# Second attention layer: softmax row-shift path reworked to one packed transpose, a negated staging tile and SBUF-to-SBUF DMAs

A Trainium2 kernel in raw Bass, reviewed for correctness before it was run.

## The reference

~~~python
import jax, jax.numpy as jnp
from jax import lax
import numpy as np
D_MODEL = 1024
BATCH = 1
SEQ = 2048
DEPTH = 2
N_META = 16
BLOCK = 128
ROPE_THETA = 10000.0
NORM_EPS = 1e-6
NEG_INF = -1e30
A_HEADS = 16
A_KV_HEADS = 2
A_HEAD_DIM = D_MODEL // A_HEADS
A_GROUP = A_HEADS // A_KV_HEADS
A_WINDOW = 128
A_Q_W = A_HEADS * A_HEAD_DIM
A_KV_W = A_KV_HEADS * A_HEAD_DIM
A_QKV = A_Q_W + 2 * A_KV_W
B_HEADS = 16
B_NOPE = 64
B_ROPE = 32
B_V = 64
B_Q_RANK = D_MODEL // 4
B_KV_RANK = D_MODEL // 8
B_IN = B_Q_RANK + B_KV_RANK + B_ROPE
N_GROUPS = 4
EXPERTS_PER_GROUP = 8
N_EXPERTS = N_GROUPS * EXPERTS_PER_GROUP
TOP_K = 2
D_EXPERT = D_MODEL // 4
MOE_BLOCK = 128
N_A_LAYERS = (DEPTH + 1) // 2
N_B_LAYERS = DEPTH // 2
kernel_name = "hybrid_swa_sink_mla_hier_moe_meta"
def rms_norm(x, g):
    xf = x.astype(jnp.float32)
    y = xf * lax.rsqrt(jnp.mean(xf * xf, axis=-1, keepdims=True) + NORM_EPS)
    return (y * g.astype(jnp.float32)).astype(x.dtype)
def rope_tables(length, dim):
    inv_freq = 1.0 / (ROPE_THETA ** (jnp.arange(0, dim, 2, dtype=jnp.float32) / dim))
    ang = jnp.arange(length, dtype=jnp.float32)[:, None] * inv_freq[None, :]
    return jnp.cos(ang), jnp.sin(ang)
def apply_rope(x, cos, sin):
    half = x.shape[-1] // 2
    xf = x.astype(jnp.float32)
    x1, x2 = xf[..., :half], xf[..., half:]
    return jnp.concatenate([x1 * cos - x2 * sin, x2 * cos + x1 * sin], axis=-1).astype(x.dtype)
def sink_softmax(s, sink):
    m = jnp.maximum(jnp.max(s, axis=-1, keepdims=True), sink)
    p = jnp.exp(s - m)
    return p / (jnp.sum(p, axis=-1, keepdims=True) + jnp.exp(sink - m))
def swa_sink_attention(h, w_qkv, b_qkv, sinks, w_o, b_o):
    B, L, _ = h.shape
    n_blk = (L - N_META) // BLOCK
    qkv = h @ w_qkv + b_qkv
    q = qkv[..., :A_Q_W].reshape(B, L, A_KV_HEADS, A_GROUP, A_HEAD_DIM)
    k = qkv[..., A_Q_W:A_Q_W + A_KV_W].reshape(B, L, A_KV_HEADS, A_HEAD_DIM)
    v = qkv[..., A_Q_W + A_KV_W:].reshape(B, L, A_KV_HEADS, A_HEAD_DIM)
    cos, sin = rope_tables(L, A_HEAD_DIM)
    q = apply_rope(q, cos[:, None, None], sin[:, None, None]) * (A_HEAD_DIM ** -0.5)
    k = apply_rope(k, cos[:, None], sin[:, None])
    sink = sinks.astype(jnp.float32).reshape(A_KV_HEADS, A_GROUP, 1, 1)
    qm, km, vm = q[:, :N_META], k[:, :N_META], v[:, :N_META]
    causal_m = jnp.tril(jnp.ones((N_META, N_META), dtype=bool))
    s_m = jnp.einsum('bqkgd,bskd->bkgqs', qm, km).astype(jnp.float32)
    p_m = sink_softmax(jnp.where(causal_m, s_m, NEG_INF), sink).astype(v.dtype)
    o_m = jnp.einsum('bkgqs,bskd->bqkgd', p_m, vm).reshape(B, N_META, A_Q_W)
    qr = q[:, N_META:].reshape(B, n_blk, BLOCK, A_KV_HEADS, A_GROUP, A_HEAD_DIM)
    kr = k[:, N_META:].reshape(B, n_blk, BLOCK, A_KV_HEADS, A_HEAD_DIM)
    vr = v[:, N_META:].reshape(B, n_blk, BLOCK, A_KV_HEADS, A_HEAD_DIM)
    def band(t, t_meta):
        prev = jnp.concatenate([jnp.zeros_like(t[:, :1]), t[:, :-1]], axis=1)
        meta = jnp.broadcast_to(t_meta[:, None], (B, n_blk) + t_meta.shape[1:])
        return jnp.concatenate([meta, prev, t], axis=2)
    kb, vb = band(kr, km), band(vr, vm)
    i = jnp.arange(BLOCK)[:, None]
    j = jnp.arange(BLOCK)[None, :]
    blk = jnp.arange(n_blk)[:, None, None]
    prev_ok = ((BLOCK + i - j) < A_WINDOW)[None] & (blk > 0)
    cur_ok = ((j <= i) & ((i - j) < A_WINDOW))[None]
    mask = jnp.concatenate([
        jnp.ones((n_blk, BLOCK, N_META), dtype=bool),
        jnp.broadcast_to(prev_ok, (n_blk, BLOCK, BLOCK)),
        jnp.broadcast_to(cur_ok, (n_blk, BLOCK, BLOCK))], axis=-1)
    s = jnp.einsum('bnqkgd,bnskd->bnkgqs', qr, kb).astype(jnp.float32)
    p = sink_softmax(jnp.where(mask[:, None, None], s, NEG_INF), sink).astype(v.dtype)
    o_r = jnp.einsum('bnkgqs,bnskd->bnqkgd', p, vb).reshape(B, n_blk * BLOCK, A_Q_W)
    o = jnp.concatenate([o_m, o_r], axis=1)
    return o @ w_o + b_o
def mla_attention(h, w_in, q_norm, kv_norm, w_uq, w_ukv, w_o):
    B, L, _ = h.shape
    n_blk = (L - N_META) // BLOCK
    c = h @ w_in
    c_q = c[..., :B_Q_RANK]
    c_kv = c[..., B_Q_RANK:B_Q_RANK + B_KV_RANK]
    k_pe = c[..., B_Q_RANK + B_KV_RANK:]
    q = (rms_norm(c_q, q_norm) @ w_uq).reshape(B, L, B_HEADS, B_NOPE + B_ROPE)
    kv = (rms_norm(c_kv, kv_norm) @ w_ukv).reshape(B, L, B_HEADS, B_NOPE + B_V)
    q_nope, q_pe = q[..., :B_NOPE], q[..., B_NOPE:]
    k_nope, v = kv[..., :B_NOPE], kv[..., B_NOPE:]
    cos, sin = rope_tables(L, B_ROPE)
    scale = (B_NOPE + B_ROPE) ** -0.5
    q_nope = q_nope * scale
    q_pe = apply_rope(q_pe, cos[:, None], sin[:, None]) * scale
    k_pe = apply_rope(k_pe, cos, sin)
    causal_m = jnp.tril(jnp.ones((N_META, N_META), dtype=bool))
    s_m = (jnp.einsum('bqhd,bshd->bhqs', q_nope[:, :N_META], k_nope[:, :N_META])
           + jnp.einsum('bqhd,bsd->bhqs', q_pe[:, :N_META], k_pe[:, :N_META])).astype(jnp.float32)
    p_m = jax.nn.softmax(jnp.where(causal_m, s_m, NEG_INF), axis=-1).astype(v.dtype)
    o_m = jnp.einsum('bhqs,bshd->bqhd', p_m, v[:, :N_META]).reshape(B, N_META, B_HEADS * B_V)
    qn_blocks = q_nope[:, N_META:].reshape(B, n_blk, BLOCK, B_HEADS, B_NOPE).transpose(1, 0, 2, 3, 4)
    qp_blocks = q_pe[:, N_META:].reshape(B, n_blk, BLOCK, B_HEADS, B_ROPE).transpose(1, 0, 2, 3, 4)
    k_pos = jnp.arange(L)
    def attend_block(args):
        qn, qp, b = args
        q_pos = N_META + b * BLOCK + jnp.arange(BLOCK)
        s = (jnp.einsum('bqhd,bshd->bhqs', qn, k_nope)
             + jnp.einsum('bqhd,bsd->bhqs', qp, k_pe)).astype(jnp.float32)
        s = jnp.where(k_pos[None, :] <= q_pos[:, None], s, NEG_INF)
        p = jax.nn.softmax(s, axis=-1).astype(v.dtype)
        return jnp.einsum('bhqs,bshd->bqhd', p, v)
    o_r = lax.map(attend_block, (qn_blocks, qp_blocks, jnp.arange(n_blk)))
    o_r = o_r.transpose(1, 0, 2, 3, 4).reshape(B, n_blk * BLOCK, B_HEADS * B_V)
    o = jnp.concatenate([o_m, o_r], axis=1)
    return o @ w_o
def hierarchical_moe(h, w_group, b_group, w_router, b_router, w_gate, w_up, w_down):
    B, L, D = h.shape
    T = B * L
    x = h.reshape(T, D)
    g_prob = jax.nn.softmax((x @ w_group).astype(jnp.float32) + b_group.astype(jnp.float32), axis=-1)
    g_p, g_idx = lax.top_k(g_prob, 1)
    e_logits = ((x @ w_router).astype(jnp.float32) + b_router.astype(jnp.float32)).reshape(T, N_GROUPS, EXPERTS_PER_GROUP)
    e_logits = jnp.take_along_axis(e_logits, g_idx[:, :, None], axis=1)[:, 0]
    e_prob = jax.nn.softmax(e_logits, axis=-1)
    e_p, e_idx = lax.top_k(e_prob, TOP_K)
    weights = g_p * e_p / jnp.sum(e_p, axis=-1, keepdims=True)
    expert_ids = g_idx * EXPERTS_PER_GROUP + e_idx
    n_slots = T * TOP_K
    slot_expert = expert_ids.reshape(-1)
    slot_token = jnp.repeat(jnp.arange(T), TOP_K)
    slot_weight = weights.reshape(-1)
    order = jnp.argsort(slot_expert)
    se, st, sw = slot_expert[order], slot_token[order], slot_weight[order]
    counts = jnp.bincount(slot_expert, length=N_EXPERTS)
    starts = jnp.cumsum(counts) - counts
    padded = (counts + MOE_BLOCK - 1) // MOE_BLOCK * MOE_BLOCK
    pends = jnp.cumsum(padded)
    pstarts = pends - padded
    dest = pstarts[se] + jnp.arange(n_slots) - starts[se]
    n_blocks = -(-(n_slots + N_EXPERTS * (MOE_BLOCK - 1)) // MOE_BLOCK)
    buf = jnp.zeros((n_blocks * MOE_BLOCK, D), x.dtype).at[dest].set(x[st])
    block_expert = jnp.minimum(jnp.searchsorted(pends, jnp.arange(n_blocks) * MOE_BLOCK, side='right'), N_EXPERTS - 1)
    def expert_block(args):
        xb, e = args
        return (jax.nn.silu(xb @ w_gate[e]) * (xb @ w_up[e])) @ w_down[e]
    y_buf = lax.map(expert_block, (buf.reshape(n_blocks, MOE_BLOCK, D), block_expert)).reshape(-1, D)
    y = jax.ops.segment_sum(y_buf[dest] * sw[:, None].astype(y_buf.dtype), st, num_segments=T)
    return y.reshape(B, L, D)
def setup_inputs(seed: int = 0) -> dict:
    key = jax.random.key(seed)
    ks = iter(jax.random.split(key, 32))
    f32 = jnp.float32
    def nrm(shape):
        return jax.random.normal(next(ks), shape, f32)
    def dense(shape, fan_in):
        return nrm(shape) * (fan_in ** -0.5)
    def gain(shape):
        return 1.0 + 0.02 * nrm(shape)
    return {
        "x": nrm((BATCH, SEQ, D_MODEL)),
        "meta_tokens": nrm((N_META, D_MODEL)),
        "attn_norm": gain((DEPTH, D_MODEL)),
        "ffn_norm": gain((DEPTH, D_MODEL)),
        "final_norm": gain((D_MODEL,)),
        "a_w_qkv": dense((N_A_LAYERS, D_MODEL, A_QKV), D_MODEL),
        "a_b_qkv": 0.02 * nrm((N_A_LAYERS, A_QKV)),
        "a_sinks": 0.5 * nrm((N_A_LAYERS, A_HEADS)),
        "a_w_o": dense((N_A_LAYERS, A_Q_W, D_MODEL), A_Q_W),
        "a_b_o": 0.02 * nrm((N_A_LAYERS, D_MODEL)),
        "b_w_in": dense((N_B_LAYERS, D_MODEL, B_IN), D_MODEL),
        "b_q_norm": gain((N_B_LAYERS, B_Q_RANK)),
        "b_kv_norm": gain((N_B_LAYERS, B_KV_RANK)),
        "b_w_uq": dense((N_B_LAYERS, B_Q_RANK, B_HEADS * (B_NOPE + B_ROPE)), B_Q_RANK),
        "b_w_ukv": dense((N_B_LAYERS, B_KV_RANK, B_HEADS * (B_NOPE + B_V)), B_KV_RANK),
        "b_w_o": dense((N_B_LAYERS, B_HEADS * B_V, D_MODEL), B_HEADS * B_V),
        "moe_w_group": dense((DEPTH, D_MODEL, N_GROUPS), D_MODEL),
        "moe_b_group": 0.01 * nrm((DEPTH, N_GROUPS)),
        "moe_w_router": dense((DEPTH, D_MODEL, N_EXPERTS), D_MODEL),
        "moe_b_router": 0.01 * nrm((DEPTH, N_EXPERTS)),
        "moe_w_gate": dense((DEPTH, N_EXPERTS, D_MODEL, D_EXPERT), D_MODEL),
        "moe_w_up": dense((DEPTH, N_EXPERTS, D_MODEL, D_EXPERT), D_MODEL),
        "moe_w_down": dense((DEPTH, N_EXPERTS, D_EXPERT, D_MODEL), D_EXPERT),
    }
def reference(x, meta_tokens, attn_norm, ffn_norm, final_norm,
              a_w_qkv, a_b_qkv, a_sinks, a_w_o, a_b_o,
              b_w_in, b_q_norm, b_kv_norm, b_w_uq, b_w_ukv, b_w_o,
              moe_w_group, moe_b_group, moe_w_router, moe_b_router,
              moe_w_gate, moe_w_up, moe_w_down):
    B = x.shape[0]
    meta = jnp.broadcast_to(meta_tokens[None].astype(x.dtype), (B, N_META, D_MODEL))
    h = jnp.concatenate([meta, x], axis=1)
    for i in range(DEPTH):
        hn = rms_norm(h, attn_norm[i])
        if i % 2 == 0:
            j = i // 2
            mix = swa_sink_attention(hn, a_w_qkv[j], a_b_qkv[j], a_sinks[j], a_w_o[j], a_b_o[j])
        else:
            j = i // 2
            mix = mla_attention(hn, b_w_in[j], b_q_norm[j], b_kv_norm[j], b_w_uq[j], b_w_ukv[j], b_w_o[j])
        h = h + mix
        h = h + hierarchical_moe(rms_norm(h, ffn_norm[i]), moe_w_group[i], moe_b_group[i],
                                 moe_w_router[i], moe_b_router[i],
                                 moe_w_gate[i], moe_w_up[i], moe_w_down[i])
    return rms_norm(h, final_norm)[:, N_META:]
_drawn_inputs = setup_inputs
def setup_inputs(seed=0):
    import zlib
    import numpy as np
    out = dict(_drawn_inputs(seed))
    spreads = {}
    factors = {'final_norm': 2.877,
     'a_sinks': 6.854,
     'b_q_norm': 5.696,
     'b_kv_norm': 6.176,
     'moe_b_group': 3.599}
    for name, (base, spread) in spreads.items():
        noise = np.random.default_rng([zlib.crc32(name.encode()), seed]).standard_normal(out[name].shape)
        drawn = base * np.exp(spread * noise) if base else spread * noise
        out[name] = __import__('jax').numpy.asarray(drawn.astype(out[name].dtype))
    for name, factor in factors.items():
        out[name] = (out[name] * factor).astype(out[name].dtype)
    return out
~~~

## The kernel before

This version passed the check below.

Parts that the change does not touch are left out, as marked.

~~~python
import math
from contextlib import ExitStack
import concourse.bass as bass
import numpy as np
from concourse import mybir
F32 = mybir.dt.float32
F32R = mybir.dt.float32r
BF16 = mybir.dt.bfloat16
I32 = mybir.dt.int32
U32 = mybir.dt.uint32
ALU = mybir.AluOpType
ACT = mybir.ActivationFunctionType
AX = mybir.AxisListType
P = 128
D = 1024
DC = D // P
SEQ = 2048
META = 16
NT = 1 + SEQ // P
ROWS = NT * P
EPS = 1e-6
MASKED = -1e30
HEADS, HD = 16, 64
QW, KVW = HEADS * HD, 2 * HD
QKV = QW + 2 * KVW
BAND = META + 2 * P
A_SCALE = HD ** -0.5
QR, KVR, ROPE = D // 4, D // 8, 32
B_IN = QR + KVR + ROPE
QD = HD + ROPE
B_SCALE = QD ** -0.5
KEYS = META + SEQ
GROUPS, PER, EXPERTS = 4, 8, 32
FE = D // 4
FC = FE // P
CAP = 160
OVER = -(-(KEYS - CAP) // P)
STRIDE = CAP + OVER * P
SLOTS = EXPERTS * STRIDE + 2 * P
TC = [(0, P), (P, CAP - P)]
EARLY = 10
BEYOND = 2 * KEYS // P
# ... lines 43 to 78 left out
class Space:
# ... lines 80 to 85 left out
    def sb(self, name, shape, dt=F32):
        return self.ctx.enter_context(self.nc.sbuf_tensor(f"{self.tag}_{name}", shape, dt))
    def ps(self, name, shape, dt=F32):
        return self.ctx.enter_context(self.nc.psum_tensor(f"{self.tag}_{name}", shape, dt))
    def sem(self, name):
        self.taken.append(self.nc.alloc_semaphore(f"{self.tag}_{name}"))
# ... lines 92 to 102 left out
def attention_a(nc, io, dram):
    with ExitStack() as ctx:
        s = Space(nc, ctx, "aa")
        PAIRS = HEADS // 2
        NP = NT * PAIRS
        NH = NP // 4
        GW = [512, 512, QKV - 1024]
# ... lines 110 to 145 left out
        NS = len(staged)
        PRJ = s.ps("PRJ", [P, 512])
        S = s.ps("S", [P, 2, 2, 512])
        PT = s.ps("PT", [P, 2, 512])
        O = s.ps("O", [P, 512])
# ... lines 151 to 181 left out
        NCONST = 3
# ... lines 183 to 188 left out
        with nc.Block() as block:
            @block.sync
            def _(sp):
                sp.dma_start(ident[:, :], io["ident"]).then_inc(early, 16)
                sp.dma_start(gcol[:, :], io["gain_a"]).then_inc(early, 16)
                def load_x(n):
# ... lines 195 to 236 left out
            def _(pool):
# ... lines 238 to 264 left out
                def scale(H):
# ... lines 266 to 269 left out
                    for c in range(2):
                        band = heads[:, 4 * c:4 * c + 4, META:BAND]
                        nc.gpsimd.tensor_tensor(band, band, by[:, 4 * c:4 * c + 4].unsqueeze(2).to_broadcast([P, 4, 2 * P]), ALU.mult).then_inc(scaled, 1)
                    nc.gpsimd.tensor_tensor(pmeta[:, H % 2, :].rearrange("p (h k) -> p h k", k=META), heads[:, :, 0:META],
                                            by.unsqueeze(2).to_broadcast([P, 8, META]), ALU.mult).then_inc(scaled, 1)
                    pool.drain()
                for n in range(NT):
# ... lines 277 to 299 left out
            def _(act):
# ... lines 301 to 313 left out
                def raise_q(n, b):
                    act.wait_ge(flipped_qk, 3 * n + 1 + b)
                    if n >= 2:
                        act.wait_ge(scored, PAIRS * (n - 1))
                    nc.scalar.copy(q_hi[:, n % 2, 4 * b:4 * b + 4, :].rearrange("p c t -> p (c t)"), PRJ[:, :]).then_inc(qk_high, 1)
                def raise_k(n):
                    act.wait_ge(flipped_qk, 3 * n + 3)
# ... lines 321 to 377 left out
            def _(dve):
# ... lines 379 to 394 left out
                def lower_q(n, b):
                    dve.wait_ge(qk_high, 3 * n + 1 + b)
                    nc.vector.tensor_tensor(q_lo[:, n % 2, 4 * b:4 * b + 4, :].rearrange("p c t -> p (c t)"), PRJ[:, :],
                                            q_hi[:, n % 2, 4 * b:4 * b + 4, :].rearrange("p c t -> p (c t)").bitcast(F32), ALU.subtract).then_inc(qk_low, 1)
                def lower_k(n):
                    dve.wait_ge(qk_high, 3 * n + 3)
# ... lines 401 to 482 left out
            def _(pe):
# ... lines 484 to 520 left out
                def flip_k(n):
                    pe.wait_ge(roped, 2 * n + 2)
                    pe.wait_ge(qk_low, 3 * n + 2)
                    nc.tensor.transpose(PRJ[:, 0:P], qr[:, QW:], ident[:, :]).then_inc(flipped_qk, 1)
                def job(p, k):
                    if k < 2 and live(p + 2):
# ... lines 527 to 536 left out
                for q in range(NP + 7):
# ... lines 538 to 552 left out
                    if 0 <= u < NP:
# ... lines 554 to 563 left out
                        if i == 3:
                            pe.wait_ge(scaled, 3 * H + 3)
                            pe.wait_ge(copied_dve, 3 * H + 2)
                            nc.tensor.transpose(PT[:, 0, 0:P], pmeta[:, H % 2, :], ident[:, :]).then_inc(flipped, 1)
                    u = q - 7
                    if 0 <= u < NP:
# ... lines 570 to 592 left out
def project_and_route(nc, io, dram, keep, layer):
    with ExitStack() as ctx:
        s = Space(nc, ctx, f"pr{layer}")
        first = layer == 0
        NL = GROUPS + EXPERTS
        skip = 0 if first else 1
        T = NT - skip
# ... lines 600 to 650 left out
        PR = s.ps("PR", [P, 2, 512])
        TX = s.ps("TX", [P, 2, 512])
        LG = s.ps("LG", [P, 512])
        RK = s.ps("RK", [P, 512])
        consts = s.sem("consts")
        early = s.sem("early")
        NEARLY = 3 if first else 2
        w_in = s.sems("w_in", 4)
        w_high, w_split = s.sem("w_high"), s.sem("w_split")
        NCLEAR = 4 if first else 1
# ... lines 661 to 687 left out
        with nc.Block() as block:
            @block.sync
            def _(sp):
# ... lines 691 to 729 left out
                def step(i):
                    if i.turn is None and i.c == 0:
# ... lines 732 to 737 left out
                        sp.dma_start(gain[:, :], bcast(io["ffn_norm"][layer, :], D)).then_inc(early, 16)
                        sp.dma_start(ident[:, :], io["ident"]).then_inc(early, 16)
                    j = i.back(1)
                    if i.back(-1).live(T):
# ... lines 742 to 1004 left out
def experts(nc, io, dram, keep, layer):
    with ExitStack() as ctx:
        s = Space(nc, ctx, f"ex{layer}")
        REST = CAP - P
        QN = P // REST
# ... lines 1010 to 1035 left out
        T = s.ps("T", [P, 2, 512])
        G = s.ps("G", [P, 2, 512])
        U = s.ps("U", [P, 2, 512])
        Y = s.ps("Y", [P, 2, 512])
# ... lines 1040 to 1065 left out
        with nc.Block() as block:
            @block.sync
            def _(sp):
# ... lines 1069 to 1074 left out
                def step(e):
                    if e.c == 0 and e.turn is None:
                        slots_of(e)
                        sp.dma_start(quarter[:, :], io["quarter"]).then_inc(early, 16)
                        sp.dma_start(ident[:, :], io["ident"]).then_inc(consts, 16)
                        slots_of(e.back(-1))
                        sp.dma_start(index[:, :], io["iota"][0:1, :]).then_inc(consts, 16)
# ... lines 1082 to 1162 left out
            def _(dve):
# ... lines 1164 to 1184 left out
                def list_beyond(k):
# ... lines 1186 to 1202 left out
                    if k == 7:
                        nc.vector.reduce_sum(whose[:, :], grid[:, :, :], AX.X)
                    if k == 8:
                        nc.vector.tensor_tensor(grid[:, :, :], grid[:, :, :], across(blocks[:, :], BEYOND, EXPERTS), ALU.mult)
                    if k == 9:
                        nc.vector.reduce_sum(ahead[:, :], grid[:, :, :], AX.X)
                        nc.vector.tensor_scalar(whose[:, :], whose[:, :], float(EXPERTS - 1), None, ALU.min)
                    if k == 10:
# ... lines 1211 to 1253 left out
            def _(pe):
                pe.wait_ge(consts, 32)
                def step(e):
                    if e.live(EXPERTS):
                        pe.wait_ge(x_in[e.slot4], (e.uses4 + 1) * 16)
                        for b in range(2):
# ... lines 1260 to 1263 left out
                            for c in range(4 * b, 4 * b + 4):
                                last = nc.tensor.transpose(T[:, (b + e.c) % 2, P * (c % 4):P * (c % 4) + P], x[:, e.slot4, P * c:P * c + P], ident[:, :])
                            last.then_inc(flipped, 1)
                        pe.wait_ge(x_act, e.count(2, 1))
                        pe.wait_ge(xr_in[e.slot4], (e.uses4 + 1) * 16)
                        for k in range(DC // QN):
                            last = nc.tensor.transpose(T[:, e.c % 2, P * k:P * k + P], xr[:, e.slot4, P * k:P * k + P], ident[:, :])
                        last.then_inc(flipped, 1)
                    f = e.back(1)
# ... lines 1273 to 1285 left out
                    if g.live(EXPERTS):
                        pe.wait_ge(d_split, g.count(1, 1))
                        pe.wait_ge(h_ready, g.count(1, 1))
                        for b in range(2):
                            if g.after(1):
                                pe.wait_ge(y_act if b else y_dve, g.count(2 if b else 1, 0))
                            for k in range(FC):
                                hi, lo = h_hi[:, g.slot, k, :], h_lo[:, g.slot, k, :]
                                w = slice(512 * b, 512 * b + 512)
                                to = Y[:, (b + g.c) % 2, :]
                                nc.tensor.matmul(to, hi, wd_hi[:, k, w], start=(k == 0), stop=False)
# ... lines 1297 to 1306 left out
def combine_and_project_b(nc, io, dram, keep):
    with ExitStack() as ctx:
        s = Space(nc, ctx, "pb")
        win = s.sb("win", [P, DC, B_IN])
        wuq = s.sb("wuq", [P, QR // P, HEADS * QD])
        wuk = s.sb("wuk", [P, HEADS * HD])
        wuv = s.sb("wuv", [P, HEADS * HD])
        win_hi, win_lo = s.sb("win_hi", [P, DC, B_IN], F32R), s.sb("win_lo", [P, DC, B_IN], F32R)
        wuq_hi, wuq_lo = s.sb("wuq_hi", [P, QR // P, HEADS * QD], F32R), s.sb("wuq_lo", [P, QR // P, HEADS * QD], F32R)
        wuv_hi, wuv_lo = s.sb("wuv_hi", [P, HEADS * HD], F32R), s.sb("wuv_lo", [P, HEADS * HD], F32R)
        gain = s.sb("gain", [P, D])
        gq = s.sb("gq", [P, QR])
        gkv = s.sb("gkv", [P, KVR])
        ident = s.sb("ident", [P, P])
        half = s.sb("half", [P, 2])
        h = s.sb("h", [P, 2, D])
# ... lines 1323 to 1337 left out
        kpeT = s.sb("kpeT", [ROPE, 2, P])
        q = s.sb("q", [P, 2, HEADS * QD])
        qrot = s.sb("qrot", [P, HEADS, ROPE])
        qT = s.sb("qT", [QD, 2, HEADS, P])
        kT = s.sb("kT", [P, 2, DC, P])
        v = s.sb("v", [P, 2, HEADS * HD])
        B = s.ps("B", [P, 8, 512])
# ... lines 1345 to 1373 left out
        def columns(i):
            if i.turn is None:
                return slice(0, META) if i.c == 0 else slice(META + (i.c - 1) * P, META + i.c * P)
            return bass.ds(i.n * P - (P - META), P)
        with nc.Block() as block:
            @block.sync
            def _(sp):
# ... lines 1381 to 1391 left out
                sp.dma_start(gain[:, :], bcast(io["attn_norm"][1, :], D)).then_inc(gain_in, 16)
                sp.dma_start(ident[:, :], io["ident"]).then_inc(ident_in, 16)
                for cc in range(0, DC, 4):
                    sp.dma_start(win[:, cc:cc + 4, :], io["b_w_in"][0].rearrange("(c p) n -> p c n", p=P)[:, cc:cc + 4, :]).then_inc(win_in[cc // 4], 16)
# ... lines 1396 to 1446 left out
            def _(pool):
                nc.gpsimd.memset(half[:, :], -0.5)
                pool.drain()
                def rope(x, rot, out, i, n):
                    t = cs[:, i.slot4, :]
                    e = ROPE // 2
                    cos, nsin, sin = (t[:, a:b].unsqueeze(1).to_broadcast([P, n, b - a]) for a, b in
                                      ((0, ROPE), (ROPE, ROPE + e), (ROPE + e, 2 * ROPE)))
                    nc.gpsimd.tensor_tensor(rot[:, :, 0:e], x[:, :, e:ROPE], nsin, ALU.mult)
# ... lines 1456 to 1460 left out
                def step(i):
                    k = i.back(2)
                    if k.live():
                        pool.wait_ge(q_act, k.count(2, 2))
                        pool.wait_ge(q_dve, k.count(1, 1))
                        x = q[:, k.slot, :].rearrange("p (h d) -> p h d", d=QD)[:, :, HD:QD]
                        rope(x, qrot[:, :, :], x, k, HEADS)
                        pool.drain().then_inc(roped, 1)
# ... lines 1469 to 1491 left out
            def _(act):
# ... lines 1493 to 1502 left out
                def step(i):
# ... lines 1504 to 1540 left out
                    if k.live():
                        for a in (0, 2):
                            act.wait_ge(qflipped, k.count(4, a + 1))
                            if a == 0 and k.after(2):
                                act.wait_ge(q_out[k.slot], k.uses * 16)
                            nc.scalar.copy(qT[:, k.slot, 4 * a:4 * a + 4, :].rearrange("p c t -> p (c t)"), B[0:QD, 4 + a, :]).then_inc(qT_act, 1)
                    if j.live():
                        for a in (0, 2):
# ... lines 1549 to 1552 left out
            def _(dve):
# ... lines 1554 to 1582 left out
                def step(i):
# ... lines 1584 to 1613 left out
                    if k.live():
                        for a in (1, 3):
                            dve.wait_ge(qflipped, k.count(4, a + 1))
                            if a == 1 and k.after(2):
                                dve.wait_ge(q_out[k.slot], k.uses * 16)
                            nc.vector.tensor_copy(qT[:, k.slot, 4 * a:4 * a + 4, :].rearrange("p c t -> p (c t)"), B[0:QD, 4 + a, :]).then_inc(qT_dve, 1)
                    if i.live():
                        if i.turn is None and i.c == 0:
# ... lines 1622 to 1635 left out
            def _(pe):
# ... lines 1637 to 1641 left out
                def step(i):
                    j, k = i.back(1), i.back(2)
                    if i.live():
                        pe.wait_ge(xn_ready, i.count(1, 1))
                        for b in range(2):
                            if i.after(2):
                                pe.wait_ge(q_dve if b else q_act, k.count(1 if b else 2, 1))
                            for cc in range(4 * b, 4 * b + 4):
                                last = nc.tensor.transpose(B[:, b, P * (cc % 4):P * (cc % 4) + P], xn[:, P * cc:P * cc + P], ident[:, :])
                            last.then_inc(flipped, 1)
                    if j.live():
# ... lines 1653 to 1663 left out
                        for b in range(2):
                            if j.after(2):
                                pe.wait_ge(qT_dve if b else qT_act, j.back(2).count(2, 2))
                            w = slice(512 * b, 512 * b + 512)
                            three(B[:, 6 + b, :], cT_hi[:, 2, :], cT_lo[:, 2, :], wuv_hi[:, w], wuv_lo[:, w], True, True).then_inc(vp, 1)
                    if i.live():
# ... lines 1670 to 1677 left out
                    if k.live():
                        pe.wait_ge(roped, k.count(1, 1))
                        for a in range(4):
# ... lines 1681 to 1684 left out
                            for hh in range(4):
                                n = 4 * a + hh
                                last = nc.tensor.transpose(B[0:QD, 4 + a, P * hh:P * hh + P], q[:, k.slot, QD * n:QD * n + QD], ident[:, :])
                            last.then_inc(qflipped, 1)
                    if j.live():
                        for b in range(3):
# ... lines 1691 to 1694 left out
                            for cc in range(2):
                                w = slice(512 * b, 512 * b + 512)
                                last = three(B[:, b, :], cT_hi[:, cc, :], cT_lo[:, cc, :], wuq_hi[:, cc, w], wuq_lo[:, cc, w], cc == 0, cc == 1)
                            last.then_inc(qp, 1)
                    if i.live():
# ... lines 1700 to 1703 left out
                        for cc in range(3):
                            nc.tensor.transpose(B[:, 3, P * cc:P * cc + P], cn[:, i.slot, P * cc:P * cc + P], ident[:, :])
                        nc.tensor.transpose(B[0:ROPE, 3, 3 * P:4 * P], kpe[:, i.slot, :], ident[:, :]).then_inc(cflipped, 1)
                over_steps(pe, 0, 2 + NT, 4, NT - 1, step, unroll=4)
def attention_b(nc, io, dram):
    PAIRS = HEADS // 2
    CK = 4
    NG = (NT - 1) // 4
    RING = 6
# ... lines 1713 to 1718 left out
    for p in range(PAIRS):
        for g in range(NG):
            units += [(p, g, b) for b in range(4 * g + 5)]
    NU = len(units)
    PU = NU // PAIRS
# ... lines 1724 to 1726 left out
    for p in range(PAIRS):
        for g in range(NG):
            for t in tiles_of(g):
                scans += [(p, g, t, c) for c in range(len(chunks_of(t)))]
    work = {U: [] for U in range(-1, NU + 8)}
    taken = 0
    for U in range(-1, NU):
        while taken < len(scans) and taken < (6 if U < 0 else min(U + 22, 2 * U + 9)):
# ... lines 1735 to 1737 left out
            if taken == len(scans) or scans[taken][:2] != scan[:2]:
                p, g = scan[:2]
                at = work[U] if U < 0 else work[U + 1]
                at.append(("reduce", p, g))
                at.append(("shift", p, g))
                assert U < 0 or U + 1 < opens[p, g]
    for (p, g), U in closes.items():
        work[U + 4].append(("divide", p, g))
    jobs = [(U, job) for U in range(-1, NU + 8) for job in work[U] if job[0] != "reduce"]
    index = {job: j for j, (U, job) in enumerate(jobs)}
    shifts = [job for U, job in jobs if job[0] == "shift"]
    shift_count = {job[1:]: k + 1 for k, job in enumerate(shifts)}
    with ExitStack() as ctx:
        s = Space(nc, ctx, "ab")
        ident = s.sb("ident", [P, P])
        identb = s.sb("identb", [P, P], BF16)
        mask = s.sb("mask", [P, P], BF16)
        maskT = s.sb("maskT", [P, P], BF16)
        ones = s.sb("ones", [P, HD])
        q_hi, q_lo = s.sb("q_hi", [QD + 1, 2, 2, ROWS], F32R), s.sb("q_lo", [QD, 2, 2, ROWS], F32R)
        k_hi, k_lo = s.sb("k_hi", [QD + 1, 2, 2, KEYS], F32R), s.sb("k_lo", [QD, 2, 2, KEYS], F32R)
        v = s.sb("v", [P, 2, 2, NT, HD])
        pT = s.sb("pT", [P, RING, 2, 512])
        acc = s.sb("acc", [P, 2, 2, 512])
        mx = s.sb("mx", [P, 2, NT, NG + 1])
        m = s.sb("m", [P, 2, NT])
        den = s.sb("den", [P, 2, 512])
        o = s.sb("o", [P, 2, 512])
        S = s.ps("S", [P, 2, 512])
        O = s.ps("O", [P, 2, 512])
        W = s.ps("W", [P, 2, 2, 512])
        consts = s.sem("consts")
        cleared = s.sem("cleared")
        raw_in = s.sems("raw_in", 2)
        first_in = s.sems("first_in", NG)
        v_in = s.sems("v_in", 2)
        high, low = s.sem("high"), s.sem("low")
        filled, emptied = s.sem("filled"), s.sem("emptied")
        m_ready = s.sem("m_ready")
        shifted = s.sem("shifted")
        scored = s.sem("scored")
        exped = s.sem("exped")
        summed = s.sem("summed")
        added = s.sem("added")
        o_ready = s.sem("o_ready")
        o_out = s.sems("o_out", 2)
        def width(U):
            p, g, b = units[U]
            return 512 - max(0, P * (b - 4 * g) - META)
        def depth(U):
            p, g, b = units[U]
            return P if b < 4 * g + 4 else META
        def raw_count(p):
            return 16 * (6 * (p % 2) + 4 * (p // 2))
        def split_piece(p, i):
            g, kind, h = i // 4, i // 2 % 2, i % 2
            if kind == 0:
                cols = slice(P * (4 * g + 1), P * (4 * g + 5))
                return q_hi[0:QD, p % 2, h, cols], q_lo[0:QD, p % 2, h, cols]
            cols = slice(META + 512 * g if g else 0, META + 512 * (g + 1))
            r = QD if p < 2 else HD
            return k_hi[0:r, p % 2, h, cols], k_lo[0:r, p % 2, h, cols]
        with nc.Block() as block:
            @block.sync
            def _(sp):
# ... lines 1803 to 1807 left out
                def load(p):
# ... lines 1809 to 1811 left out
                    for h in range(2):
                        sp.dma_start(k_lo[0:HD, b, h, :].bitcast(F32), dram["kT"][2 * p + h]).then_inc(raw_in[b], 16)
                        if p < 2:
                            sp.dma_start(k_lo[HD:QD, b, h, :].bitcast(F32), dram["kpeT"]).then_inc(raw_in[b], 16)
                        sp.dma_start(q_lo[:, b, h, P:ROWS].bitcast(F32), dram["qT"][2 * p + h][:, P:ROWS]).then_inc(raw_in[b], 16)
                    if p >= 2:
                        sp.wait_ge(summed, PU * (p - 1))
                    load_v(p)
                oT = dram["oT"].rearrange("(n r) d -> r n d", r=P)
                def load_first(g):
                    qs, ks = slice(P * (4 * g + 1), P * (4 * g + 5)), slice(META + 512 * g if g else 0, META + 512 * (g + 1))
                    for h in range(2):
                        sp.dma_start(q_lo[:, 0, h, qs].bitcast(F32), dram["qT"][h][:, qs]).then_inc(first_in[g], 16)
                        sp.dma_start(k_lo[0:HD, 0, h, ks].bitcast(F32), dram["kT"][h][:, ks]).then_inc(first_in[g], 16)
                        sp.dma_start(k_lo[HD:QD, 0, h, ks].bitcast(F32), dram["kpeT"][:, ks]).then_inc(first_in[g], 16)
                load_first(0)
                sp.dma_start(identb[:, :], io["identb"]).then_inc(consts, 16)
                sp.dma_start(mask[:, :], io["mask_b"]).then_inc(consts, 16)
                sp.dma_start(ident[:, :], io["ident"]).then_inc(consts, 16)
                sp.dma_start(maskT[:, :], io["mask_bT"]).then_inc(consts, 16)
                load_first(1)
                load_v(0)
                for g in range(2, NG):
                    load_first(g)
                load(1)
                for U in range(-1, NU + 8):
                    if U >= PU and U % PU == 0 and U // PU + 1 < PAIRS:
                        load(U // PU + 1)
                    for kind, p, *at in work[U]:
                        if kind == "divide":
                            g = at[0]
                            sp.wait_ge(o_ready, NG * p + g + 1)
                            sp.dma_start(oT[:, 4 * g + 1:4 * g + 5, P * p:P * p + P],
                                         o[:, g % 2, :].rearrange("r (n t) -> r n t", t=P)).then_inc(o_out[g % 2], 16)
                for b in range(2):
                    sp.wait_ge(o_out[b], 16 * PAIRS * NG // 2)
            @block.gpsimd
            def _(pool):
                nc.gpsimd.memset(mx[:, :, :, :], -3e38)
                nc.gpsimd.memset(ones[:, :], 1.0)
                pool.drain()
                for b in range(2):
                    for h in range(2):
                        nc.gpsimd.memset(k_hi[QD:QD + 1, b, h, :].bitcast(F32), 1.0)
                    pool.drain().then_inc(cleared, 1)
                def lower(p, i):
                    hi, lo = split_piece(p, i)
                    pool.wait_ge(high, 16 * p + i + 1)
                    nc.gpsimd.tensor_tensor(lo, lo.bitcast(F32), hi.bitcast(F32), ALU.subtract).then_inc(low, 1)
                    pool.drain()
                def add(U):
                    p, g, b = units[U]
                    G, n, r = (NG * p + g) % 2, width(U), depth(U)
                    pool.wait_ge(exped, 2 * U + 2)
                    to = acc[0:r, G, :, 512 - n:512]
                    if U == opens[p, g]:
                        if NG * p + g >= 2:
                            before = (p, g - 2) if g >= 2 else (p - 1, g + 2)
                            pool.wait_ge(filled, index[("divide", *before)] + 1)
                        nc.gpsimd.tensor_copy(to, pT[0:r, U % RING, :, 0:n]).then_inc(added, 1)
                    else:
                        nc.gpsimd.tensor_tensor(to, to, pT[0:r, U % RING, :, 0:n], ALU.add).then_inc(added, 1)
                    pool.drain()
                for i in range(4):
                    lower(0, i)
# ... lines 1877 to 1898 left out
                    if U >= RING:
                        act.wait_ge(summed, U - RING + 1)
                        act.wait_ge(added, U - RING + 1)
                    for h in range(2):
                        act.wait_ge(scored, 2 * U + h + 1)
                        nc.scalar.activation(pT[0:r, U % RING, h, 0:n], S[0:r, h, 0:n], ACT.Exp, scale=B_SCALE).then_inc(exped, 1)
                    if p == 0 and u < 4:
                        for i in range(2):
                            raise_(0, 8 + 2 * u + i)
                    begin = 4 if p else 12
                    if p + 1 < PAIRS and begin <= u < begin + 8:
                        for i in range(2):
                            raise_(p + 1, 2 * (u - begin) + i)
            @block.vector
            def _(dve):
                dve.wait_ge(cleared, 1)
                def scan(j, p, g, t, c):
                    n = chunks_of(t)[c][1]
                    dve.wait_ge(filled, j + 1)
                    nc.vector.reduce_max(mx[:, :, t, c:c + 1].rearrange("p h a -> p (h a)"), W[:, j % 2, :, 0:n], AX.X).then_inc(emptied, 1)
                def reduce(p, g):
                    t0, t1 = 4 * g + 1, 4 * g + 5
                    dve.drain()
                    for h in range(2):
                        last = nc.vector.reduce_max(m[:, h, t0:t1], mx[:, h, t0:t1, 0:g + 2], AX.X)
                    last.then_inc(m_ready, 1)
                def shift(j, p, g):
                    dve.wait_ge(filled, j + 1)
                    cols = slice(P * (4 * g + 1), P * (4 * g + 5))
                    nc.vector.tensor_scalar(q_hi[QD:QD + 1, p % 2, :, cols], W[QD:QD + 1, j % 2, :, :], -1.0, None, ALU.mult).then_inc(shifted, 1)
                    dve.drain().then_inc(emptied, 1)
                def divide(j, p, g):
                    G = NG * p + g
                    dve.wait_ge(filled, j + 1)
                    dve.wait_ge(summed, closes[p, g] + 1)
                    if G >= 2:
                        dve.wait_ge(o_out[g % 2], 16 * (G // 2))
                    nc.vector.reciprocal(den[:, g % 2, :], W[:, j % 2, 0, :]).then_inc(emptied, 1)
                    dve.drain()
                    nc.vector.tensor_tensor(o[:, g % 2, :], O[:, g % 2, :], den[:, g % 2, :], ALU.mult).then_inc(o_ready, 1)
                for U in range(-1, NU + 8):
                    for job in work[U]:
                        kind, *at = job
                        if kind == "scan":
                            scan(index[job], *at)
                        if kind == "reduce":
                            reduce(*at)
                        if kind == "shift":
                            shift(index[job], *at)
                        if kind == "divide":
                            divide(index[job], *at)
            @block.tensor
            def _(pe):
                pe.wait_ge(consts, 16 * 4)
                pe.wait_ge(cleared, 1)
                def score(U):
                    p, g, b = units[U]
                    n, r = width(U), depth(U)
                    at = P * (4 * g + 5) - n
                    kb = slice(P * b, P * b + r)
                    if U == opens[1, 0]:
                        pe.wait_ge(cleared, 2)
                    if U == opens[p, g]:
                        pe.wait_ge(low, 16 * p + 4 * (g + 1))
                        pe.wait_ge(shifted, shift_count[p, g])
                    diagonal = b >= 4 * g
                    skip = META if b == 4 * g else 0
                    m = min(n, P - skip)
                    for h in range(2):
                        to, qs = S[0:r, h, 0:n], slice(at, at + n)
                        if U >= 1:
                            pe.wait_ge(exped, 2 * U + h - 1)
                        nc.tensor.matmul(to, k_hi[:, p % 2, h, kb], q_hi[:, p % 2, h, qs], start=True, stop=False)
                        nc.tensor.matmul(to, k_hi[0:QD, p % 2, h, kb], q_lo[:, p % 2, h, qs], start=False, stop=False)
                        last = nc.tensor.matmul(to, k_lo[:, p % 2, h, kb], q_hi[0:QD, p % 2, h, qs], start=False, stop=not diagonal)
                        if diagonal:
                            last = nc.tensor.matmul(S[0:r, h, 0:m], identb[:, 0:r], maskT[:, skip:skip + m], start=False, stop=True)
                        last.then_inc(scored, 1)
                def room(j):
                    if j >= 2:
                        pe.wait_ge(emptied, j - 1)
                def scan(j, p, g, t, c):
                    lo, n = chunks_of(t)[c]
                    pe.wait_ge(high, 16 * p + 4 * (g + 1))
                    room(j)
                    diagonal = c == len(chunks_of(t)) - 1
                    for h in range(2):
                        last = nc.tensor.matmul(W[:, j % 2, h, 0:n], q_hi[0:QD, p % 2, h, P * t:P * t + P], k_hi[0:QD, p % 2, h, lo:lo + n],
                                                start=True, stop=not diagonal)
                    if diagonal:
                        d = min(P, n)
                        for h in range(2):
                            last = nc.tensor.matmul(W[:, j % 2, h, n - d:n], identb[:, :], mask[:, 0:d], start=False, stop=True)
                    last.then_inc(filled, 1)
                def shift(j, p, g):
                    pe.wait_ge(m_ready, NG * p + g + 1)
                    room(j)
                    for h in range(2):
                        for k in range(4):
                            one = m[:, h, 4 * g + 1 + k:4 * g + 2 + k]
                            last = nc.tensor.transpose(W[:, j % 2, h, P * k:P * k + P], one.to_broadcast([P, P]), ident[:, :])
                    last.then_inc(filled, 1)
                def divide(j, p, g):
                    G = NG * p + g
                    pe.wait_ge(added, closes[p, g] + 1)
                    room(j)
                    for h in range(2):
                        last = nc.tensor.matmul(W[HD * h:HD * h + HD, j % 2, 0, :], ones[:, :], acc[:, G % 2, h, :], start=True, stop=True)
                    last.then_inc(filled, 1)
                def attend(U):
                    p, g, b = units[U]
                    n, r, G = width(U), depth(U), NG * p + g
                    pe.wait_ge(exped, 2 * U + 2)
                    if U == opens[p, g]:
                        pe.wait_ge(v_in[p % 2], 64 * (p // 2 + 1))
                        if G >= 2:
                            pe.wait_ge(o_ready, G - 1)
                    for h in range(2):
                        last = nc.tensor.matmul(O[HD * h:HD * h + HD, G % 2, 512 - n:512], v[0:r, p % 2, h, b, :], pT[0:r, U % RING, h, 0:n],
                                                start=(U == opens[p, g]), stop=(U == closes[p, g]), skip_group_check=True)
                    last.then_inc(summed, 1)
                for U in range(-1, NU + 8):
                    if 0 <= U < NU:
                        score(U)
                    for job in work[U]:
                        kind, *at = job
                        if kind == "scan":
                            scan(index[job], *at)
                        if kind == "shift":
                            shift(index[job], *at)
                        if kind == "divide":
                            divide(index[job], *at)
                    if U % 2:
# ... lines 2032 to 2034 left out
def experts_beyond(nc, io, dram, keep, layer):
    extra = keep["extra"]
    def entry(at, most):
        return nc.values_load(extra[0:1, at], min_val=0, max_val=most)
    n = entry(slice(0, 1), BEYOND)
    with nc.If(n > 0):
        with nc.Fori(0, BEYOND // 8) as o:
# ... lines 2042 to 2048 left out
def expert_block(nc, io, dram, layer, e, start):
    with ExitStack() as ctx:
        s = Space(nc, ctx, f"eb{layer}")
        ident = s.sb("ident", [P, P])
        wg = s.sb("wg", [P, DC, FE])
        wu = s.sb("wu", [P, DC, FE])
# ... lines 2055 to 2061 left out
        T = s.ps("T", [P, 2, 512])
        G = s.ps("G", [P, 512])
        U = s.ps("U", [P, 512])
        Y = s.ps("Y", [P, 2, 512])
# ... lines 2066 to 2070 left out
        with nc.Block() as block:
            @block.sync
            def _(sp):
                sp.dma_start(slot[:, :], dram["slot"][bass.ds(start, P), :]).then_inc(slot_in, 16)
                sp.dma_start(ident[:, :], io["ident"]).then_inc(ident_in, 16)
                for w, name in ((wg, "moe_w_gate"), (wu, "moe_w_up")):
                    sp.dma_start(w[:, :, :].rearrange("p c f -> p (c f)"),
# ... lines 2078 to 2105 left out
            def _(pe):
                pe.wait_ge(ident_in, 16)
                pe.wait_ge(x_in, 16)
                for b in range(2):
                    for c in range(4 * b, 4 * b + 4):
                        last = nc.tensor.transpose(T[:, b, P * (c % 4):P * (c % 4) + P],
                                                   x[:, :].rearrange("p (q c) -> p c q", c=DC)[:, c, :], ident[:, :])
                    last.then_inc(flipped, 1)
                pe.wait_ge(gu_in, 32)
# ... lines 2115 to 2127 left out
def finish(nc, io, dram, keep, out):
    with ExitStack() as ctx:
# ... lines 2130 to 2147 left out
        NB = NT - 1
        DEEP = 8
# ... lines 2150 to 2210 left out
def program(nc, io, out):
    dram = {}
    def scratch(name, shape, dt=F32):
        dram[name] = nc.dram_tensor(f"scratch_{name}", shape, dt, kind="Internal").ap()
# ... lines 2215 to 2218 left out
    scratch("y", (2 * ROWS, D))
    scratch("qT", (HEADS, QD, ROWS))
    scratch("kT", (HEADS, HD, KEYS))
    scratch("kpeT", (ROPE, KEYS))
# ... lines 2223 to 2238 left out
INPUTS = ["x", "meta_tokens", "attn_norm", "ffn_norm", "final_norm", "a_w_qkv", "a_b_qkv", "a_sinks", "a_w_o", "a_b_o",
          "b_w_in", "b_q_norm", "b_kv_norm", "b_w_uq", "b_w_ukv", "b_w_o", "moe_w_group", "moe_b_group",
          "moe_w_router", "moe_b_router", "moe_w_gate", "moe_w_up", "moe_w_down"]
def shape_constants():
# ... lines 2243 to 2263 left out
    return {
        "ident": np.eye(P, dtype=np.float32),
        "identb": np.eye(P).astype(bf),
        "cs_a": table(HD),
# ... lines 2268 to 2273 left out
        "iota": np.tile(np.arange(EXPERTS, dtype=np.float32), (P, 1)),
        "base": np.tile(np.arange(EXPERTS, dtype=np.float32) * STRIDE, (P, 1)),
        "info": info.reshape(NT, P, 7).transpose(1, 0, 2).reshape(P, 7 * NT),
    }
def kernel(**inputs):
# ... lines 2279 to 2288 left out
    io = {k[3:]: nc.dram_tensor(k, a.shape, mybir.dt.from_np(a.dtype), kind="ExternalInput").ap() for k, a in arrays.items()}
    out = nc.dram_tensor("out", (1, SEQ, D), F32, kind="ExternalOutput").ap()
# ... lines 2291 to 2294 left out
~~~

## The change

The shift row of `q_hi` was built with eight broadcast transposes per pair and query group, followed by a one-partition vector operation over 1024 columns. This version packs the row maxima of a group into eight columns of a 128x128 tile `m` and transposes that tile once. The vector engine negates and rounds eight short rows into `turned`, and two small DMAs lay each head's four rows end to end in partition `QD` of `q_hi`. The aim is to take work off the tensor and vector engines while keeping the values the same.

~~~diff
--- before.py
+++ after.py
@@ -1759,9 +1759,10 @@
         v = s.sb("v", [P, 2, 2, NT, HD])
         pT = s.sb("pT", [P, RING, 2, 512])
         acc = s.sb("acc", [P, 2, 2, 512])
         mx = s.sb("mx", [P, 2, NT, NG + 1])
-        m = s.sb("m", [P, 2, NT])
+        m = s.sb("m", [P, P])
+        turned = s.sb("turned", [P, P], F32R)
         den = s.sb("den", [P, 2, 512])
         o = s.sb("o", [P, 2, 512])
         S = s.ps("S", [P, 2, 512])
         O = s.ps("O", [P, 2, 512])
@@ -1773,8 +1774,9 @@
         v_in = s.sems("v_in", 2)
         high, low = s.sem("high"), s.sem("low")
         filled, emptied = s.sem("filled"), s.sem("emptied")
         m_ready = s.sem("m_ready")
+        m_turned = s.sem("m_turned")
         shifted = s.sem("shifted")
         scored = s.sem("scored")
         exped = s.sem("exped")
         summed = s.sem("summed")
@@ -1837,8 +1839,14 @@
                 for U in range(-1, NU + 8):
                     if U >= PU and U % PU == 0 and U // PU + 1 < PAIRS:
                         load(U // PU + 1)
                     for kind, p, *at in work[U]:
+                        if kind == "shift":
+                            g = at[0]
+                            sp.wait_ge(m_turned, shift_count[p, g])
+                            for h in range(2):
+                                sp.dma_start(q_hi[QD:QD + 1, p % 2, h, P * (4 * g + 1):P * (4 * g + 5)].bitcast(F32),
+                                             turned[32 * g + 4 * h:32 * g + 4 * h + 4, :].bitcast(F32)).then_inc(shifted, 16)
                         if kind == "divide":
                             g = at[0]
                             sp.wait_ge(o_ready, NG * p + g + 1)
                             sp.dma_start(oT[:, 4 * g + 1:4 * g + 5, P * p:P * p + P],
@@ -1848,8 +1856,9 @@
             @block.gpsimd
             def _(pool):
                 nc.gpsimd.memset(mx[:, :, :, :], -3e38)
                 nc.gpsimd.memset(ones[:, :], 1.0)
+                nc.gpsimd.memset(m[:, :], 0.0)
                 pool.drain()
                 for b in range(2):
                     for h in range(2):
                         nc.gpsimd.memset(k_hi[QD:QD + 1, b, h, :].bitcast(F32), 1.0)
@@ -1919,14 +1928,15 @@
                 def reduce(p, g):
                     t0, t1 = 4 * g + 1, 4 * g + 5
                     dve.drain()
                     for h in range(2):
-                        last = nc.vector.reduce_max(m[:, h, t0:t1], mx[:, h, t0:t1, 0:g + 2], AX.X)
+                        last = nc.vector.reduce_max(m[:, 32 * g + 4 * h:32 * g + 4 * h + 4], mx[:, h, t0:t1, 0:g + 2], AX.X)
                     last.then_inc(m_ready, 1)
                 def shift(j, p, g):
                     dve.wait_ge(filled, j + 1)
-                    cols = slice(P * (4 * g + 1), P * (4 * g + 5))
-                    nc.vector.tensor_scalar(q_hi[QD:QD + 1, p % 2, :, cols], W[QD:QD + 1, j % 2, :, :], -1.0, None, ALU.mult).then_inc(shifted, 1)
+                    if NG * p + g >= NG:
+                        dve.wait_ge(shifted, 32 * (NG * (p - 1) + g + 1))
+                    nc.vector.tensor_scalar(turned[32 * g:32 * g + 8, :], W[32 * g:32 * g + 8, j % 2, 0, 0:P], -1.0, None, ALU.mult).then_inc(m_turned, 1)
                     dve.drain().then_inc(emptied, 1)
                 def divide(j, p, g):
                     G = NG * p + g
                     dve.wait_ge(filled, j + 1)
@@ -1959,9 +1969,9 @@
                     if U == opens[1, 0]:
                         pe.wait_ge(cleared, 2)
                     if U == opens[p, g]:
                         pe.wait_ge(low, 16 * p + 4 * (g + 1))
-                        pe.wait_ge(shifted, shift_count[p, g])
+                        pe.wait_ge(shifted, 32 * shift_count[p, g])
                     diagonal = b >= 4 * g
                     skip = META if b == 4 * g else 0
                     m = min(n, P - skip)
                     for h in range(2):
@@ -1992,13 +2002,9 @@
                     last.then_inc(filled, 1)
                 def shift(j, p, g):
                     pe.wait_ge(m_ready, NG * p + g + 1)
                     room(j)
-                    for h in range(2):
-                        for k in range(4):
-                            one = m[:, h, 4 * g + 1 + k:4 * g + 2 + k]
-                            last = nc.tensor.transpose(W[:, j % 2, h, P * k:P * k + P], one.to_broadcast([P, P]), ident[:, :])
-                    last.then_inc(filled, 1)
+                    nc.tensor.transpose(W[:, j % 2, 0, 0:P], m[:, :], ident[:, :]).then_inc(filled, 1)
                 def divide(j, p, g):
                     G = NG * p + g
                     pe.wait_ge(added, closes[p, g] + 1)
                     room(j)
~~~

## The check

The check is the build for the chip, then a run in the instruction-level simulator with its race detector on. The run must end, and the outputs must be finite and agree with the reference within bounds. The ways it can end:

A. it passes
B. a data race: two accesses to the same memory (SBUF, PSUM or DRAM) that nothing orders, a PSUM bank conflict among them
C. a semaphore race: a wait that different increments can meet, or an increment or clear that is not ordered with a wait and can change what the wait sees
D. deadlock or hang: instructions wait on each other for ever, whether the build finds the cycle, the simulator stops, or the run times out
E. NaN or inf turns up in an output or on the way
F. wrong values: finite, but they differ from the reference by more than the check allows
G. a read of memory that was never written or still holds another tile's data, or an access out of bounds
H. the build refuses the kernel: no space, an operand or instruction that the hardware rules do not allow, or a check of the builder such as low-precision accumulation
I. the chip stops the program with an error

## The review, before the run

**Layout and values.** `reduce` writes column `32*g + 4*h + k`. After the transpose, row `32*g + 4*h + k` of `W` holds tile k's maxima along the free axis. Four rows of 128 read in order give columns `P*(4*g+1)` to `P*(4*g+5)`, as before. `turned` is F32R, so DVE still rounds, and the DMA copies bits. Numerics are unchanged.

**`m`.** PE now reads all 128 columns. The Pool memset precedes `cleared`, on which both DVE and PE wait. The next `reduce` cannot overwrite `m` under the transpose, because DVE's own `shift` first waits `filled, j + 1`. Unused columns are zero, so nothing is read unwritten.

**`W`.** The transpose fills one bank of slot `j % 2`. `room(j)` and the drain that increments `emptied` are unchanged. Start partitions 0, 32, 64 and 96 are on quadrant boundaries.

**`turned`.** DVE rewrites rows `32*g..` one pair later, after `shifted >= 32*(NG*(p-1)+g+1)`. PE already forced every shift through (p-1,3) to finish, at `opens[p-1,3]`, before it transposed for (p,0). This reuse holds.

**`q_hi` row QD, write after read.** Scores of pair p-2 precede the transpose for (p,g) in PE order. That transpose leads through `filled` and `m_turned` to the DMA, so this is safe.

**Deadlock.** SP, DVE and PE walk `work[U]` in the same order. SP's longest stall is `load(k+1)` at U=44k, on `summed >= 44k`. PE satisfies it within about 8 steps, and SP's next shift, (k,2), is needed only at 44k+14. No cycle found.

**Space.** About 0.9 KiB per partition is added to roughly 192 KiB. The Trainium skill's SBUF page gives about 208 KiB usable.

**DMA shape.** The destination is [1, 512] and the source [4, 128]. Element counts match and the source partition is dim 0, so addressing is right. A builder that insists on equal shapes would refuse it.

**`shifted`, least trusted.** It used to be incremented by one in-order engine. Now each shift issues two DMAs, each doing `.then_inc(shifted, 16)`, all on one semaphore. PE waits `32 * shift_count[p, g]`. That is sound only if no later shift's DMA can be issued before that count is reached.

The schedule, with `chunks_of` inferred from 512-wide chunks and `0:g + 2`, is as follows. A pair has 5+9+13+17 = 44 scans, and also 44 units. Past the ramp, `taken` reaches U+22.

- Group (p,0) ends at U=44p-17, so its shift is in `work[44p-16]`. Its consumer is `opens[p,0]` = 44p.
- Group (p,1) ends at 44p-8, so its shift is in `work[44p-7]`, before 44p.

For p=1, shift (1,0) is at U=28, shift (1,1) at U=37, and PE first waits for (1,0) at U=44 with `shifted >= 160`. By then SP may have issued the DMAs of shift 6, whose increments go to the same semaphore.

Nothing makes shift 6's DMAs wait for shift 5's. SP waits only on `m_turned` and, at U=30, on `o_ready`. DVE's guard at (1,1) is `shifted >= 64`, which earlier shifts already met. So 160 can be reached by part of shift 5 and part of shift 6, and PE could score with stale shift columns.

The Trainium skill's DMA page says two in-flight DMAs sharing a semaphore can satisfy each other's count, and that the same queue does not order completions. The same ambiguity arises at g=0 for every p from 1 to 7. Pair 0 and groups 1 to 3 are clean, because their waits precede the next shift.

Elsewhere the kernel splits DMA semaphores by slot (`o_out[g % 2]`, `first_in[g]`, `v_in[p % 2]`). `shifted` has no such split. In simulated time shift 5 probably lands long before shift 6 is issued, so values would come out right. A detector that judges by ordering should still object.

A 0.19, B 0.08, C 0.59, D 0.02, E 0.01, F 0.02, G 0.01, H 0.07, I 0.01

Forecast: C

## The result

The version failed with a semaphore race.

~~~text
SemaphoreRace: PE (I-20899) waits for semaphore $118 ab_shifted >= 160, which can be met by SP (I-14857) (incremented it to 144), SP (I-14858) (incremented it to 160) and also by SP (I-14862) (incremented it to 176), SP (I-14863) (incremented it to 192): on hardware the wait may pass after either.
~~~

## The repair

A later version passed the same check. Against the failing version:

~~~diff
--- before.py
+++ after.py
@@ -1770,19 +1770,19 @@
         consts = s.sem("consts")
         cleared = s.sem("cleared")
         raw_in = s.sems("raw_in", 2)
         first_in = s.sems("first_in", NG)
         v_in = s.sems("v_in", 2)
         high, low = s.sem("high"), s.sem("low")
         filled, emptied = s.sem("filled"), s.sem("emptied")
         m_ready = s.sem("m_ready")
         m_turned = s.sem("m_turned")
-        shifted = s.sem("shifted")
+        shifted = s.sems("shifted", NG)
         scored = s.sem("scored")
         exped = s.sem("exped")
         summed = s.sem("summed")
         added = s.sem("added")
         o_ready = s.sem("o_ready")
         o_out = s.sems("o_out", 2)
         def width(U):
             p, g, b = units[U]
             return 512 - max(0, P * (b - 4 * g) - META)
@@ -1839,19 +1839,19 @@
                 for U in range(-1, NU + 8):
                     if U >= PU and U % PU == 0 and U // PU + 1 < PAIRS:
                         load(U // PU + 1)
                     for kind, p, *at in work[U]:
                         if kind == "shift":
                             g = at[0]
                             sp.wait_ge(m_turned, shift_count[p, g])
                             for h in range(2):
                                 sp.dma_start(q_hi[QD:QD + 1, p % 2, h, P * (4 * g + 1):P * (4 * g + 5)].bitcast(F32),
-                                             turned[32 * g + 4 * h:32 * g + 4 * h + 4, :].bitcast(F32)).then_inc(shifted, 16)
+                                             turned[32 * g + 4 * h:32 * g + 4 * h + 4, :].bitcast(F32)).then_inc(shifted[g], 16)
                         if kind == "divide":
                             g = at[0]
                             sp.wait_ge(o_ready, NG * p + g + 1)
                             sp.dma_start(oT[:, 4 * g + 1:4 * g + 5, P * p:P * p + P],
                                          o[:, g % 2, :].rearrange("r (n t) -> r n t", t=P)).then_inc(o_out[g % 2], 16)
                 for b in range(2):
                     sp.wait_ge(o_out[b], 16 * PAIRS * NG // 2)
             @block.gpsimd
             def _(pool):
@@ -1928,19 +1928,19 @@
                 def reduce(p, g):
                     t0, t1 = 4 * g + 1, 4 * g + 5
                     dve.drain()
                     for h in range(2):
                         last = nc.vector.reduce_max(m[:, 32 * g + 4 * h:32 * g + 4 * h + 4], mx[:, h, t0:t1, 0:g + 2], AX.X)
                     last.then_inc(m_ready, 1)
                 def shift(j, p, g):
                     dve.wait_ge(filled, j + 1)
                     if NG * p + g >= NG:
-                        dve.wait_ge(shifted, 32 * (NG * (p - 1) + g + 1))
+                        dve.wait_ge(shifted[g], 32 * p)
                     nc.vector.tensor_scalar(turned[32 * g:32 * g + 8, :], W[32 * g:32 * g + 8, j % 2, 0, 0:P], -1.0, None, ALU.mult).then_inc(m_turned, 1)
                     dve.drain().then_inc(emptied, 1)
                 def divide(j, p, g):
                     G = NG * p + g
                     dve.wait_ge(filled, j + 1)
                     dve.wait_ge(summed, closes[p, g] + 1)
                     if G >= 2:
                         dve.wait_ge(o_out[g % 2], 16 * (G // 2))
                     nc.vector.reciprocal(den[:, g % 2, :], W[:, j % 2, 0, :]).then_inc(emptied, 1)
@@ -1964,19 +1964,19 @@
                 def score(U):
                     p, g, b = units[U]
                     n, r = width(U), depth(U)
                     at = P * (4 * g + 5) - n
                     kb = slice(P * b, P * b + r)
                     if U == opens[1, 0]:
                         pe.wait_ge(cleared, 2)
                     if U == opens[p, g]:
                         pe.wait_ge(low, 16 * p + 4 * (g + 1))
-                        pe.wait_ge(shifted, 32 * shift_count[p, g])
+                        pe.wait_ge(shifted[g], 32 * (p + 1))
                     diagonal = b >= 4 * g
                     skip = META if b == 4 * g else 0
                     m = min(n, P - skip)
                     for h in range(2):
                         to, qs = S[0:r, h, 0:n], slice(at, at + n)
                         if U >= 1:
                             pe.wait_ge(exped, 2 * U + h - 1)
                         nc.tensor.matmul(to, k_hi[:, p % 2, h, kb], q_hi[:, p % 2, h, qs], start=True, stop=False)
                         nc.tensor.matmul(to, k_hi[0:QD, p % 2, h, kb], q_lo[:, p % 2, h, qs], start=False, stop=False)
~~~

## Why

The fault lies in sharing one counting semaphore between DMAs of different shifts. For each shift, SP issues two DMAs, each ending `.then_inc(shifted, 16)`. PE then waits `pe.wait_ge(shifted, 32 * shift_count[p, g])` before the group's first score. Before the change, DVE alone incremented `shifted`, by one and in order, so a count named one particular shift. Two DMAs of different shifts have no such order of their own.

The message can be counted out. 160 is 32 * 5, and the fifth shift in `shifts` is (1,0), after (0,0) to (0,3). Four shifts bring the semaphore to 128. The two DMAs of (1,0) bring it to 144 and 160. The two of the sixth shift, (1,1), bring it to 176 and 192. These are the four increments that the tool lists.

The schedule puts both shifts before the wait. A pair has 44 units, and with 512-wide chunks it also has 44 scans (5 + 9 + 13 + 17); `chunks_of` is left out above, so this part is inferred.

- Shift (1,0) then falls in `work[28]`.
- Shift (1,1) falls in `work[37]`.
- PE first waits for (1,0) at `opens[1,0]`, which is U=44.

By then PE itself has issued the transposes for both shifts, and SP may have issued all four DMAs.

No line holds the later pair back. Between the two shifts SP waits on `o_ready`, for the divide at U=30, and on `m_turned`, which says that DVE has written `turned`; neither says that the DMAs of (1,0) have landed. The DVE guard in `shift`, `dve.wait_ge(shifted, 32 * (NG * (p - 1) + g + 1))`, asks for 64 at (1,1). That value had already been reached, because PE had waited for 128 at `opens[0,3]`, U=27, before it issued the transpose for (1,0). So part of shift 6 can supply the count that shift 5 still owes.

The same layout of shifts repeats at group 0 of each later pair. The tool reports only the first case.

The repair gives each group its own semaphore with `s.sems("shifted", NG)`, and the DMA increments `shifted[g]`. PE waits `pe.wait_ge(shifted[g], 32 * (p + 1))`. DMAs of (1,1) can no longer add to the count for (1,0).

The rewritten DVE guard, `dve.wait_ge(shifted[g], 32 * p)`, closes the remaining case, the next pair on the same semaphore. It stands before the `tensor_scalar` that increments `m_turned`, and SP waits for `m_turned` before it issues the DMAs. So the DMAs of (p+1,g) start only after all 32 increments of (p,g) have arrived. Each threshold can now be completed only by the two DMAs it is meant for. The two heads' DMAs still share a semaphore, which is harmless because PE waits for their sum.

This is a cure, not a silencing: PE now really waits until both rows have landed. All four changed lines belong to it. The packing in `m`, the single transpose, `turned`, the addresses of the DMAs and `m_turned` stay as they were, and the later version passed with them, so none of them had to change to cure the fault.

The evidence does not settle whether the failing version's values would have been right in the simulator, nor whether a narrower repair would pass, such as making SP wait for the previous shift's DMAs (not run).

## On a chip

It could do harm. The Trainium skill's DMA page says that two in-flight DMAs sharing a semaphore can fill each other's count, and that HWDGE posts the increments of unused engines at once, so PE could score with row `QD` of `q_hi` stale or, in pair 1, not yet written. By the inferred schedule the two shifts are about nine units apart, so the earlier DMAs may well have landed; no chip run is shown.

## The review in hindsight

The review was right and chose C. The deciding step was to set the places of the shifts beside the place of the wait: (1,0) at U=28, (1,1) at U=37, and PE's first wait at U=44 with `shifted >= 160`. It then tested each line that might have ordered the two: "SP waits only on `m_turned` and, at U=30, on `o_ready`", and the DVE guard at (1,1) is `shifted >= 64`, "which earlier shifts already met". The message names the same threshold and the increments of the same two shifts.

It also explained why the fault does not appear at 32, 64, 96 or 128: in pair 0, PE's wait comes before the transpose of the next shift. That agrees with 160 being the value reported. The unit numbers rested on an inferred `chunks_of`, and the review said so.

It closed the reuse of `turned`, the write after read on `q_hi`, and the zeroed columns of `m` with named orderings. The repaired version passed with those parts unchanged, except that the DVE guard before `turned` is rewritten now names `shifted[g]`. No real flaw shows.

## What to carry to other kernels

When a row written by one in-order engine becomes a DMA, recheck every wait on its semaphore: a cumulative count may no longer name one transfer. For each threshold, find the next DMA on the same semaphore and look for a line that keeps it from being issued until that threshold is reached. If the schedule runs ahead of the consumer, as it does here across pairs, give each in-flight slot its own semaphore and guard the reuse of that slot with a wait on the full count.
